# A change to a kernel

A Trainium2 kernel in Tile. Each change is traced through the code before it is run; then its result is given, and at the end why.

## The inputs

From the reference program:

~~~python
D_MODEL = 1024
BATCH = 1
SEQ = 2048
DEPTH = 1
D_PLE = 256
GRID_W = 64
D_SSM = 512
SSM_GROUP = 16
N_SSM_GROUPS = D_SSM // SSM_GROUP
SSM_STATE = 64
DT_MIN = 1e-3
DT_MAX = 1e-1
D_NA = 512
NA_HEADS = 8
NA_HEAD_DIM = D_NA // NA_HEADS
NA_ROWS_MAX = 8
NA_COLS = 16
D_MIX = D_SSM + D_NA
D_IN_PROJ = 2 * D_SSM + 4 * D_NA
EPS = 1e-6
kernel_name = "hybrid_s5_natten_sandwich_ple_encoder"
_drawn_inputs = setup_inputs
def setup_inputs(seed: int = 0) -> dict:
    key = jax.random.key(seed)
    ks = jax.random.split(key, 24)
    f32 = jnp.float32
    G, P, H = N_SSM_GROUPS, SSM_STATE, SSM_GROUP
    nrm = lambda kk, shape, s: jax.random.normal(kk, shape, f32) * s
    n_idx = jnp.arange(P, dtype=f32)
    return {
        "x": nrm(ks[0], (BATCH, SEQ, D_MODEL), 1.0),
        "p": nrm(ks[1], (DEPTH, BATCH, SEQ, D_PLE), 1.0),
        "norm_pre": 1.0 + nrm(ks[2], (DEPTH, D_MODEL), 0.02),
        "norm_post": 1.0 + nrm(ks[3], (DEPTH, D_MODEL), 0.02),
        "w_in": nrm(ks[4], (DEPTH, D_MODEL, D_IN_PROJ), D_MODEL ** -0.5),
        "ssm_a_re": -0.5 + nrm(ks[5], (DEPTH, 2, G, P), 0.01),
        "ssm_a_im": math.pi * n_idx + nrm(ks[6], (DEPTH, 2, G, P), 0.01),
        "ssm_log_dt": jax.random.uniform(ks[7], (DEPTH, 2, G), f32,
                                         minval=math.log(DT_MIN), maxval=math.log(DT_MAX)),
        "ssm_b_re": nrm(ks[8], (DEPTH, 2, G, P, H), H ** -0.5),
        "ssm_b_im": nrm(ks[9], (DEPTH, 2, G, P, H), H ** -0.5),
        "ssm_c_re": nrm(ks[10], (DEPTH, 2, G, H, P), P ** -0.5),
        "ssm_c_im": nrm(ks[11], (DEPTH, 2, G, H, P), P ** -0.5),
        "ssm_d": nrm(ks[12], (DEPTH, G, H), 1.0),
        "w_glu": nrm(ks[13], (DEPTH, D_SSM, D_SSM), D_SSM ** -0.5),
        "b_glu": nrm(ks[14], (DEPTH, D_SSM), 0.01),
        "na_rpb": nrm(ks[15], (DEPTH, NA_HEADS, 2 * NA_ROWS_MAX - 1, 2 * NA_COLS - 1), 0.02),
        "w_out": nrm(ks[16], (DEPTH, D_MIX, D_MODEL), D_MIX ** -0.5),
        "w_ple": nrm(ks[17], (DEPTH, D_PLE, D_MODEL), D_PLE ** -0.5),
        "ple_norm": 1.0 + nrm(ks[18], (DEPTH, D_MODEL), 0.02),
        "w_ple_gate": nrm(ks[19], (DEPTH, D_MODEL, D_MODEL), D_MODEL ** -0.5),
    }
def setup_inputs(seed=0):
    import zlib
    import numpy as np
    out = dict(_drawn_inputs(seed))
    spreads = {}
    factors = {'norm_post': 15.007,
     'ssm_a_re': 200.0,
     'b_glu': 8.0,
     'na_rpb': 8.0,
     'ple_norm': 110.069,
     'ssm_b_re': 2.847,
     'ssm_b_im': 2.842,
     'ssm_c_re': 2.823,
     'ssm_c_im': 2.821}
    for name, (base, spread) in spreads.items():
        noise = np.random.default_rng([zlib.crc32(name.encode()), seed]).standard_normal(out[name].shape)
        drawn = base * np.exp(spread * noise) if base else spread * noise
        out[name] = __import__('jax').numpy.asarray(drawn.astype(out[name].dtype))
    for name, factor in factors.items():
        out[name] = (out[name] * factor).astype(out[name].dtype)
    return out
~~~

## The kernel

This version passes the check below. Parts that the changes do not touch are left out, as marked.

~~~python
import itertools
import math
from contextlib import ExitStack
import numpy as np
import concourse.bass as bass
import concourse.tile as tile
from concourse import mybir
F32 = mybir.dt.float32
F32R = mybir.dt.float32r
I32 = mybir.dt.int32
AF = mybir.ActivationFunctionType
ALU = mybir.AluOpType
PSUM = bass.MemoryType.PSUM
DRAM = bass.MemoryType.DRAM
S = 2048
DM = 1024
KT = DM // 128
G = 32
H = 16
T = 8
FAC = T + 1
OUT = T + 2
CHP = 2 * T + 3
NTAB = CHP + 12
NCH = S // T
GB = 2
NB = G // GB
GD = 2 * GB
EPS = 1e-6
RATE = (10.3, 12.3)
STEPS = 64
AHEAD = 12
REACH = 1
LAG_TURN, LAG_WEIGH = 2, 3
BIG = 1e30
SWAP = [(i + 16) % 32 for i in range(32)]
MAGIC = 12582912.0
TWO_PI = 2.0 * math.pi
def ap_of(t, offset, dims):
    return bass.AP(t.tensor, t.offset + offset, dims)
class Layer:
    def __init__(self, ctx, tc, a):
        self.ctx, self.tc, self.nc, self.a = ctx, tc, tc.nc, a
    def rsqrt_small(self, pool, v, shape, tag):
        nc = self.nc
        r = pool.tile(shape, F32, tag=tag + "r", name=tag + "r")
        t = pool.tile(shape, F32, tag=tag + "t", name=tag + "t")
        i = pool.tile(shape, I32, tag=tag + "i", name=tag + "i")
        nc.vector.tensor_scalar(i, v.bitcast(I32), 1, None, ALU.arith_shift_right)
        nc.vector.tensor_scalar(r.bitcast(I32), i, -1, 0x5F3759DF, ALU.mult, ALU.add)
        for _ in range(3):
            nc.vector.tensor_mul(t, r, r)
            nc.vector.scalar_tensor_tensor(t, t, -0.5, v, ALU.mult, ALU.mult)
            nc.vector.scalar_tensor_tensor(r, t, 1.5, r, ALU.add, ALU.mult)
        return r
    def slot(self, tag, n, shape=(128, 4096), dt=F32):
        return self.xp.tile(list(shape), dt, tag=tag, name=n, bufs={"A": 5, "B": 2, "C": 1}[tag])
    class Ring:
        def __init__(self, slot, off, shape, n):
            self.size = math.prod(shape)
            self.views = [self.shaped(slot[:, off + i * self.size : off + (i + 1) * self.size], shape) for i in range(n)]
            self.at = -1
        @staticmethod
        def shaped(v, shape):
            names = "abcd"[: len(shape)]
            return v.rearrange(f"p ({' '.join(names)}) -> p {' '.join(names)}", **dict(zip(names, shape)))
        def __add__(self, other):
            self.views = self.views + other.views
            return self
        def __call__(self):
            self.at = (self.at + 1) % len(self.views)
            return self.views[self.at]
    def setup(self):
        nc, tc, a, ctx = self.nc, self.tc, self.a, self.ctx
        self.const = ctx.enter_context(tc.tile_pool(name="const", bufs=1))
        self.dram = ctx.enter_context(tc.tile_pool(name="dram", bufs=1, space=DRAM))
        c = self.const
        self.ps = ctx.enter_context(tc.tile_pool(name="ps", bufs=1, space=PSUM))
        self.xp = ctx.enter_context(tc.tile_pool(name="xp", bufs=1))
        self.rp = ctx.enter_context(tc.tile_pool(name="rp", bufs=1))
        self.nbank = -1
        self.ident = c.tile([128, 128], F32, name="ident")
        self.gpre = c.tile([128, KT], F32, name="gpre")
        d = self.dram
        self.u_scr = [d.tile([128, T, NCH], F32, name=f"u_scr{m}") for m in range(4)]
        self.y_scr = [d.tile([4, 128, T, 64], F32, name=f"y_scr{b}") for b in range(4)]
        self.q_scr = [d.tile([128, S], F32, name=f"q_scr{m}") for m in range(4)]
        self.kk_scr = [d.tile([128, S], F32, name=f"kk_scr{m}") for m in range(4)]
        self.v_scr = [d.tile([4, 4, 128, 128], F32, name=f"v_scr{m}") for m in range(4)]
        self.zn_scr = [d.tile([128, 4, 512], F32, name=f"zn_scr{b}") for b in range(4)]
        self.zs_scr = [d.tile([128, 4, 512], F32, name=f"zs_scr{b}") for b in range(4)]
        self.k_scr = [d.tile([H, GB, 240], F32, name=f"k_scr{n}") for n in range(NB)]
        self.tab_scr = d.tile([128, NB, NTAB, 2, GD], F32, name="tab_scr")
        self.ys_scr = [d.tile([128, 4, 512], F32, name=f"ys_scr{b}") for b in range(4)]
        self.yn_scr = [d.tile([128, 4, 512], F32, name=f"yn_scr{b}") for b in range(4)]
        self.o_scr = [d.tile([128, DM], F32, name=f"o_scr{t}") for t in range(16)]
    def load_x(self, b):
        nc, a = self.nc, self.a
        th, tl = ("AA", "AA", "AB", "BC")[b]
        self.xh.append(self.slot(th, f"xh{b}", (128, KT, 512), F32R))
        self.xl.append(self.slot(tl, f"xl{b}", (128, KT, 512), F32R))
        xl, xh = self.xl[b], self.xh[b]
        xt = a["xT"].rearrange("(k p) t -> p k t", p=128)
        for kp in range(KT // 2):
            sl = slice(2 * kp, 2 * kp + 2)
            xr = self.xs.tile([128, 2, 512], F32, tag="xr", name="xr", bufs=3)
            nc.sync.dma_start(xr, xt[:, sl, 512 * b : 512 * b + 512])
            for e in range(2):
                k = 2 * kp + e
                g = self.gpre[:, k : k + 1]
                nc.scalar.activation(xh[:, k, :], xr[:, e, :], AF.Copy, scale=g)
                nc.vector.scalar_tensor_tensor(xl[:, k, :], xr[:, e, :], g, xh.bitcast(F32)[:, k, :], ALU.mult, ALU.subtract)
            yield
    def row_scale(self, b):
        nc = self.nc
        var = self.xs.tile([128, 4], F32, tag="var", name="var", bufs=2)
        for i in range(4):
            t = 512 * b + 128 * i
            xn = self.xs.tile([128, DM], F32, tag="xn", name="xn", bufs=2)
            nc.sync.dma_start(xn, self.a["x"][t : t + 128, :])
            nc.scalar.activation(xn, xn, AF.Square, accum_out=var[:, i : i + 1])
        nc.vector.tensor_scalar(var, var, 1.0 / DM, EPS, ALU.mult, ALU.add)
        r = self.rsqrt_small(self.xs, var, [128, 4], "rx")
        pb = self.ps2("pt")
        for i in range(4):
            nc.tensor.matmul(
                pb[:, 128 * i : 128 * i + 128], r[:, i : i + 1].to_broadcast([128, 128]), self.ident, start=True, stop=True
            )
        nc.scalar.copy(self.rbc[:, 512 * b : 512 * b + 512], pb)
    def w_tiles(self, pool):
        return [pool.tile([128, KT, 128], F32R, tag=t, name=t) for t in ("wh", "wl")]
    def load_half(self, w, col, half, mul=1.0):
        nc = self.nc
        wh, wl = w
        sl = slice(4 * half, 4 * half + 4)
        wr = self.rp.tile([128, 4, 128], F32, tag="raw", name="wr", bufs=2)
        nc.sync.dma_start(wr, self.a["w_in"].rearrange("(k p) c -> p k c", p=128)[:, sl, col : col + 128])
        nc.scalar.mul(wh[:, sl], wr, mul)
        nc.vector.scalar_tensor_tensor(wl[:, sl], wr, mul, wh.bitcast(F32)[:, sl], ALU.mult, ALU.subtract)
    def load_w(self, col, pool=None, mul=1.0):
        w = self.w_tiles(pool or self.wp)
        for half in range(2):
            self.load_half(w, col, half, mul)
        return w
    def dense(self, *args, **kw):
        return self.run_steps(self.dense_steps(*args, **kw))
    @staticmethod
    def run_steps(steps):
        while True:
            try:
                next(steps)
            except StopIteration as e:
                return e.value
    def dense_steps(self, w, b, banks=4, tag=None):
        nc = self.nc
        wh, wl = w
        ps = self.bank(banks) if tag is None else self.tagged(tag)
        n = 0
        for k in range(KT):
            for st, mv in ((wh, self.xh[b]), (wh, self.xl[b]), (wl, self.xh[b])):
                nc.tensor.matmul(ps, st[:, k, :], mv[:, k, :], start=n == 0, stop=n == 3 * KT - 1)
                n += 1
                yield
        return ps
    def bank(self, n=3):
        self.nbank = (self.nbank + 1) % n
        return self.tagged(("pm", "pm", "pm", "pv")[self.nbank])
    def tagged(self, t):
        return self.ps.tile([128, 512], F32, tag=t, name="pd", bufs={"pm": 3, "pv": 1}.get(t, 2))
    def ps2(self, tag):
        return self.ps.tile([128, 512], F32, tag=tag, name="p_" + tag, bufs=2)
    def project(self, col, evac):
        w = self.load_w(col, mul=0.125 if 1024 <= col < 1536 else 1.0)
        for b in range(4):
            evac(b, self.dense(w, b), self.rbc[:, 512 * b : 512 * b + 512])
    def start(self):
        nc, a = self.nc, self.a
        w = [self.w_tiles(self.xs if m == 2 else self.wp) for m in range(3)]
        x = self.load_x(0)
        for half in range(2):
            for m in range(3):
# ... lines 182 to 184 left out
                if m != 1:
                    next(x, None)
        nc.sync.dma_start(self.ident, a["ident"])
        self.ssm_tables()
        for b in range(4):
            if b:
                self.run_steps(self.load_x(b))
            self.row_scale(b)
            ps = [self.dense(w[m], b, tag=("pv", "qk", "qk")[m] if b % 2 else "pm") for m in range(3)]
            for m in range(3):
                self.ev_u(m)(b, ps[m], self.rbc[:, 512 * b : 512 * b + 512])
    def ev_u(self, m):
        def f(b, ps, rb):
            nc = self.nc
            t = self.ev.tile([128, T, 64], F32, tag="ev", name="ev_u")
            nc.vector.tensor_mul(
                t[:, ::-1, :], ps.rearrange("p (c t) -> p t c", t=T), rb.rearrange("p (c t) -> p t c", t=T)
            )
            nc.sync.dma_start(self.u_scr[m][:, :, 64 * b : 64 * b + 64], t)
        return f
    def ev_z(self, scr, m, mul):
        def f(b, ps, rb):
            nc = self.nc
            t = self.ev.tile([128, 512], F32, tag="ev", name="ev_z")
            nc.vector.scalar_tensor_tensor(t, ps, mul, rb, ALU.mult, ALU.mult)
            th = self.ev.tile([128, 512], F32, tag="ev", name="ev_th")
            nc.scalar.activation(th, t, AF.Tanh, scale=0.5 / mul)
            nc.vector.scalar_tensor_tensor(t, th, 1.0, t, ALU.add, ALU.mult)
            nc.sync.dma_start(scr[b][:, m], t)
        return f
    def ev_q(self, m):
        def f(b, ps, rb):
            nc = self.nc
            t = self.ev.tile([128, 512], F32, tag="ev", name="ev_q")
            v = lambda z: z.rearrange("p (r j c) -> p j r c", j=4, c=16)
            nc.vector.tensor_mul(t.rearrange("p (j r c) -> p j r c", j=4, c=16), v(ps), v(rb))
            nc.sync.dma_start(self.q_scr[m][:, 512 * b : 512 * b + 512], t)
        return f
    def rotated(self, t, ps, rb):
        nc = self.nc
        v = lambda x: x.rearrange("p (r c) -> p r c", c=64)
        nc.vector.tensor_mul(v(t)[:, :, 0:56], v(ps)[:, :, 8:64], v(rb)[:, :, 8:64])
        nc.vector.tensor_mul(v(t)[:, :, 56:64], v(ps)[:, :, 0:8], v(rb)[:, :, 0:8])
    def rot_rows(self, b):
        for lo in (0, 4):
            row = (8 * b + lo - 4) % 32
            yield slice(64 * lo, 64 * lo + 256), slice(64 * row, 64 * row + 256)
    def ev_k(self, m):
        def f(b, ps, rb):
            nc = self.nc
            t = self.ev.tile([128, 512], F32, tag="ev", name="ev_k")
            self.rotated(t, ps, rb)
            for s, d in self.rot_rows(b):
                nc.sync.dma_start(self.kk_scr[m][:, d], t[:, s])
        return f
    def ev_v(self, m):
        def f(b, ps, rb):
            nc = self.nc
            t = self.ev.tile([128, 4, 8, 16], F32, tag="ev", name="ev_v")
            n3 = lambda x: x[:, 0:512].rearrange("p (r c) -> p r c", c=64)[:, :, 8:56].rearrange("p r (j c) -> p j r c", c=16)
            w3 = lambda x: ap_of(x, 56, [list(x.ap[0]), [64, 8], [-56, 2], [1, 8]])
            nc.vector.tensor_mul(t[:, 0:3], n3(ps), n3(rb))
            nc.vector.tensor_mul(t[:, 3].rearrange("p r (h c) -> p r h c", h=2), w3(ps), w3(rb))
# ... lines 248 to 250 left out
            vt = self.ev.tile([128, 4, 128], F32, tag="ev", name="ev_vt")
# ... lines 252 to 254 left out
            nc.sync.dma_start(v[b, 0:64], vt[64:128])
        return f
    def ssm_tables(self):
        nc, a = self.nc, self.a
        E, V = nc.gpsimd, nc.vector
        N = 2 * G
        p, c = self.gt, self.st
        def new(tag):
            return p.tile([128, N], F32, tag=tag, name=tag)
        ar, ai, ld = new("ar"), new("ai"), new("ld")
        nc.sync.dma_start(ar, a["a_re"])
        nc.sync.dma_start(ai, a["a_im"])
        nc.sync.dma_start(ld, ap_of(a["log_dt"], 0, [[0, 128], [1, N]]))
        sgn = c.tile([128, 1], F32, name="sgn")
        nc.sync.dma_start(sgn, a["sgn"])
        nsgn = c.tile([128, 1], F32, name="nsgn")
        E.tensor_scalar(nsgn, sgn, -1.0, 1.0, ALU.mult, ALU.mult)
        hpi = c.tile([128, 1], F32, name="hpi")
        E.memset(hpi, math.pi / 2)
        dt, mag, phi, k, t1, t2 = new("dt"), new("mag"), new("phi"), new("kk"), new("t1"), new("t2")
        nc.scalar.activation(dt, ld, AF.Exp)
        E.tensor_mul(t1, dt, ar)
        nc.scalar.activation(mag, t1, AF.Exp)
        E.tensor_mul(phi, dt, ai)
        E.tensor_scalar(k, phi, 1.0 / TWO_PI, MAGIC, ALU.mult, ALU.add)
        E.tensor_scalar(k, k, MAGIC, 1.0, ALU.subtract, ALU.mult)
        c1 = 6.28125
        c2 = float((np.float32(TWO_PI - c1).view(np.int32) & np.int32(-4096)).view(np.float32))
        c3 = float(np.float32(TWO_PI - c1 - c2))
        for cc in (c1, c2, c3):
            E.tensor_scalar(t1, k, -cc, 1.0, ALU.mult, ALU.mult)
            E.tensor_add(phi, phi, t1)
        lim = float(np.float32(3.1415925))
        V.tensor_scalar(phi, phi, lim, -lim, ALU.min, ALU.max)
        sin, cos, ab = new("sin"), new("cos"), new("ab")
        nc.scalar.activation(sin, phi, AF.Sin)
        V.tensor_scalar(ab, phi, -1.0, None, ALU.mult)
        V.tensor_max(ab, ab, phi)
        nc.scalar.activation(cos, ab, AF.Sin, scale=-1.0, bias=hpi)
        tab = self.slot("C", "tab")[:, : NB * NTAB * 2 * GD].rearrange("p (n k r g) -> p n k r g", n=NB, k=NTAB, r=2)
        w = lambda t: t.rearrange("p (n g) -> p n g", n=NB)
        ent = lambda k0, n, ri: tab[:, :, k0 : k0 + n, ri, :]
        one = lambda k0, ri: tab[:, :, k0, ri, :]
        rpt = lambda k0, n, ri: ap_of(tab, (k0 * 2 + ri) * GD, [list(tab.ap[0]), [NTAB * 2 * GD, NB], [0, n], [1, GD]])
        E.memset(one(0, 0), 1.0)
        E.memset(one(0, 1), 0.0)
        E.tensor_mul(one(1, 0), w(mag), w(cos))
        E.tensor_mul(one(1, 1), w(mag), w(sin))
        nre, den = new("nre"), new("den")
        E.tensor_scalar(w(nre), one(1, 0), -1.0, 1.0, ALU.add, ALU.mult)
        E.tensor_mul(den, ar, ar)
        E.tensor_mul(t1, ai, ai)
        E.tensor_add(den, den, t1)
        V.reciprocal(den, den)
        E.tensor_mul(t1, nre, ar)
        E.tensor_mul(w(t2), one(1, 1), w(ai))
        E.tensor_add(t1, t1, t2)
        E.tensor_mul(one(FAC, 0), w(t1), w(den))
        E.tensor_mul(w(t1), one(1, 1), w(ar))
        E.tensor_mul(t2, nre, ai)
        E.tensor_sub(t1, t1, t2)
        E.tensor_mul(t1, t1, den)
        E.tensor_scalar(one(FAC, 1), w(t1), sgn, 1.0, ALU.mult, ALU.mult)
        def cmul(src, by, dst, n):
            t = [p.tile([128, NB, 4, GD], F32, tag=f"cm{i}", name=f"cm{i}")[:, :, 0:n, :] for i in range(4)]
            for o, x, y in zip(t, (0, 1, 0, 1), (0, 1, 1, 0)):
                E.tensor_mul(o, ent(src, n, x), rpt(by, n, y))
            E.tensor_sub(ent(dst, n, 0), t[0], t[1])
            E.tensor_add(ent(dst, n, 1), t[2], t[3])
        for n in (1, 2, 4):
            cmul(1, n, n + 1, n)
        for ri in range(2):
            E.tensor_scalar(one(CHP, ri), one(T, ri), 1.0, 1.0, ALU.mult, ALU.mult)
        for n in (1, 2, 4):
            cmul(CHP, CHP + n - 1, CHP + n, n)
        for n in range(4):
            cmul(CHP + 7 + n, CHP + 7 + n, CHP + 8 + n, 1)
        for k0, n in ((0, 4), (4, 5)):
            E.tensor_scalar(ent(OUT + k0, n, 0), ent(k0, n, 0), nsgn, 1.0, ALU.mult, ALU.mult)
            E.tensor_scalar(ent(OUT + k0, n, 1), ent(k0, n, 1), -1.0, 1.0, ALU.mult, ALU.mult)
        for k0, n in ((0, T + 1), (CHP, 12)):
            E.tensor_scalar(ent(k0, n, 1), ent(k0, n, 1), sgn, 1.0, ALU.mult, ALU.mult)
        nc.sync.dma_start(self.tab_scr, tab)
        self.dcol = c.tile([H, G], F32, name="dcol")
        nc.sync.dma_start(self.dcol, a["ssm_d"])
    def ssm_gen(self, n):
        nc, a, w = self.nc, self.a, self.sw
        E = nc.gpsimd
        tab = w.tile([128, CHP, 2, GD], F32, tag="tab", name="tab", bufs=1)
        nc.sync.dma_start(tab, self.tab_scr[:, n, 0:CHP])
        chp = w.tile([128, NTAB - CHP, 2, GD], F32, tag="chp", name="chp", bufs=2)
        nc.sync.dma_start(chp, self.tab_scr[:, n, CHP:])
        raw = w.tile([128, 4, GD, H], F32, tag="raw", name="raw", bufs=1)
        nc.sync.dma_start(raw, a["bc"][:, n])
        sh = [128, GD, H]
        y1 = w.tile(sh, F32, tag="y1", name="y1", bufs=1)
        y2 = w.tile(sh, F32, tag="y2", name="y2", bufs=1)
        bc = lambda ri: tab[:, FAC, ri, :].unsqueeze(2).to_broadcast(sh)
        E.tensor_mul(y1, raw[:, 0], bc(0))
        E.tensor_mul(y2, raw[:, 1], bc(1))
        E.tensor_add(y1, y1, y2)
        nc.vector.stream_shuffle(y2, y1, SWAP)
        et = w.tile([128, GD, T, H], F32, tag="et", name="et", bufs=1)
        gt = w.tile([128, GD, T + 1, H], F32, tag="gt", name="gt", bufs=2)
        tmp = w.tile([128, GB, T + 1, H], F32, tag="gtmp", name="gtmp", bufs=1)
        def gen(out, x1, x2, d, k0, step, cnt):
            sel = slice(GB * d, GB * d + GB)
            sh4 = [128, GB, cnt, H]
            co = lambda ri: ap_of(tab, k0 * 2 * GD + ri * GD + GB * d,
                                  [list(tab.ap[0]), [1, GB], [step * 2 * GD, cnt], [0, H]])
            o = out[:, sel, 0:cnt, :]
            b4 = lambda x: x[:, sel, :].unsqueeze(2).to_broadcast(sh4)
            t = tmp[:, :, 0:cnt, :]
            E.tensor_mul(o, b4(x1), co(0))
            E.tensor_mul(t, b4(x2), co(1))
            E.tensor_add(o, o, t)
        gen(et, y1, y2, 0, 0, 1, T)
        gen(et, y1, y2, 1, T - 1, -1, T)
        gen(gt, raw[:, 2], raw[:, 3], 0, OUT, 1, T + 1)
        gen(gt, raw[:, 2], raw[:, 3], 1, OUT + T, -1, T + 1)
        pw = self.ps2("qk")
        for i in range(GD):
            nc.tensor.transpose(pw[:, 128 * i : 128 * i + 128], et[:, i].rearrange("p t h -> p (t h)"), self.ident)
        win = w.tile([128, GD, 128], F32, tag="win", name="win", bufs=2)
        nc.scalar.copy(win, pw.rearrange("p (g s) -> p g s", g=GD))
        pk = self.ps2("qk")
        kal = w.tile([H, GB, 240], F32, tag="kal", name="kal", bufs=1)
        for g in range(GB):
            pg = pk[0:H, 240 * g : 240 * g + 240]
            nc.tensor.matmul(pg[:, 0:128], y1[:, GB + g, :], gt[:, GB + g, 1:, :].rearrange("p t h -> p (t h)"),
                             start=g == 0, stop=False, skip_group_check=True)
            nc.tensor.matmul(pg[:, 112:240], y1[:, g, :], gt[:, g, :T, :].rearrange("p t h -> p (t h)"),
                             start=False, stop=g == GB - 1, skip_group_check=True)
        nc.scalar.copy(kal, pk[0:H, 0 : 240 * GB].rearrange("p (g x) -> p g x", g=GB))
        for g in range(GB):
            col = GB * n + g
            nc.vector.scalar_tensor_tensor(kal[:, g, 112:128], self.ident[0:H, 0:H], self.dcol[:, col : col + 1],
                                           kal[:, g, 112:128], ALU.mult, ALU.add)
        m = w.tile([128, GB, 128], F32, tag="m", name="m", bufs=2)
        nc.sync.dma_start(self.k_scr[n], kal)
        nc.sync.dma_start(m, ap_of(self.k_scr[n], 0, [[16, T], [GB * 240, H], [240, GB], [1, 128]]))
        return chp, win, gt, m
    def ssm_batch(self, n, chp, win, gt, m):
        nc, w = self.nc, self.sw
        V = nc.vector
        LB, NBK = 8, NCH // 8
        u = w.tile([128, GB, NCH], F32, tag="u", name="u", bufs=2)
        for g in range(GB):
            gg = GB * n + g
            nc.sync.dma_start(u[:, g, :], self.u_scr[gg // 8][16 * (gg % 8) : 16 * (gg % 8) + 16].rearrange("h t c -> t h c"))
        x = w.tile([128, GD, NCH + 1], F32, tag="x", name="x", bufs=2)
        nc.gpsimd.memset(x[:, :, 0:1], 0.0)
        rev = lambda t, base: ap_of(t, base + NCH - 1, [list(t.ap[0]), [-1, NCH]])
        for d in range(2):
            pv = self.ps2("pt")
            for g in range(GB):
                mv = u[:, g, :] if d == 0 else rev(u, g * NCH)
                nc.tensor.matmul(pv[:, NCH * g : NCH * g + NCH], win[:, GB * d + g, :], mv, start=True, stop=True)
            nc.scalar.copy(x[:, GB * d : GB * d + GB, 1:], pv.rearrange("p (g c) -> p g c", g=GB))
        xb = x[:, :, 1:].rearrange("p g (b j) -> p g b j", j=LB)
        sh = [128, GD, NBK]
        def axpy(src, dst, idx, nb):
            s2 = [128, GD, nb]
            sw = w.tile(sh, F32, tag="sw", name="sw", bufs=2)[:, :, 0:nb]
            t1 = w.tile(sh, F32, tag="t1", name="t1", bufs=2)[:, :, 0:nb]
            t2 = w.tile(sh, F32, tag="t2", name="t2", bufs=2)[:, :, 0:nb]
            V.stream_shuffle(sw, src, SWAP)
            V.tensor_mul(t1, src, chp[:, idx, 0, :].unsqueeze(2).to_broadcast(s2))
            V.tensor_mul(t2, sw, chp[:, idx, 1, :].unsqueeze(2).to_broadcast(s2))
            V.tensor_add(t1, t1, t2)
            V.tensor_add(dst, dst, t1)
        for j in range(1, LB):
            axpy(xb[:, :, :, j - 1], xb[:, :, :, j], 0, NBK)
        car = w.tile(sh, F32, tag="car", name="car", bufs=1)
        V.tensor_copy(car, xb[:, :, :, LB - 1])
        for k in range(5):
            dd = 1 << k
            axpy(car[:, :, 0 : NBK - dd], car[:, :, dd:], 7 + k, NBK - dd)
        scar = w.tile(sh, F32, tag="scar", name="scar", bufs=1)
        V.stream_shuffle(scar, car, SWAP)
        for gi in range(GD):
            ta = w.tile([128, NBK - 1, LB], F32, tag="ta", name="ta", bufs=2)
            tb = w.tile([128, NBK - 1, LB], F32, tag="tb", name="tb", bufs=1)
            for o, cc, ri in ((ta, car, 0), (tb, scar, 1)):
                nc.gpsimd.tensor_mul(
                    o,
                    cc[:, gi, 0 : NBK - 1].unsqueeze(2).to_broadcast([128, NBK - 1, LB]),
                    ap_of(chp, ri * GD + gi, [list(chp.ap[0]), [0, NBK - 1], [2 * GD, LB]]),
                )
            nc.gpsimd.tensor_add(ta, ta, tb)
            V.tensor_add(xb[:, gi, 1:, :], xb[:, gi, 1:, :], ta)
        py = self.ps2("qk")
        for g in range(GB):
            o = py[:, NCH * g : NCH * g + NCH]
            nc.tensor.matmul(o, m[:, g, :], u[:, g, :], start=True, stop=False)
            nc.tensor.matmul(o, gt[:, g, 1:, :].rearrange("p t h -> p (t h)"), x[:, g, 0:NCH], start=False, stop=False)
            nc.tensor.matmul(o, gt[:, GB + g, :T, :].rearrange("p t h -> p (t h)"), rev(x, (GB + g) * (NCH + 1)),
                             start=False, stop=True)
        y = w.tile([128, GB, NCH], F32, tag="y", name="y", bufs=1)
# ... lines 454 to 461 left out
    def phase1(self):
        tc, nc = self.tc, self.nc
        self.es1 = es = ExitStack()
        P = lambda name, bufs, **kw: es.enter_context(tc.tile_pool(name=name, bufs=bufs, **kw))
        self.st = P("st", 1)
        self.rbc = self.st.tile([128, S], F32, name="rbc")
        self.wp = P("wp", 2)
        self.ev = P("ev", 3)
        with tc.tile_pool(name="xs", bufs=1) as self.xs, tc.tile_pool(name="gt", bufs=1) as self.gt:
            self.xh, self.xl = [], []
            self.start()
        jobs = [(384, self.ev_u(3))]
        for c, ev in ((1024, self.ev_q), (1536, self.ev_k), (2048, self.ev_v)):
            jobs += [(c + 128 * m, ev(m)) for m in range(4)]
        jobs += [(2560 + 128 * m, self.ev_z(self.zn_scr, m, 0.5)) for m in range(4)]
        jobs.append((512, self.ev_z(self.zs_scr, 0, 0.25)))
        with tc.tile_pool(name="sw", bufs=1) as self.sw:
            for n in range(len(jobs)):
                if n < NB:
                    self.ssm_batch(n, *self.ssm_gen(n))
                self.project(*jobs[n])
        self.rt = self.ctx.enter_context(tc.tile_pool(name="rt", bufs=1, side="right"))
        tail = P("tail", 1)
        ws = [self.load_w(512 + 128 * m, tail if m == 3 else None) for m in range(1, 4)]
        self.tail = [(w, self.ev_z(self.zs_scr, m + 1, 0.25)) for m, w in enumerate(ws)]
        for b in range(2):
            for _ in self.zs(b):
                pass
    def zs(self, b):
        for w, ev in self.tail:
            ps = yield from self.dense_steps(w, b, 3)
            ev(b, ps, self.rbc[:, 512 * b : 512 * b + 512])
    def glu_weights(self):
        nc, a = self.nc, self.a
        w = self.slot("B", "glu_w").bitcast(F32R)
        self.wgh, self.wgl = (w[:, o : o + 2048].rearrange("p (k c) -> p k c", k=4) for o in (0, 2048))
        for k in range(4):
            wr = self.rp.tile([128, 512], F32, tag="raw", name="raw", bufs=2)
# ... lines 500 to 502 left out
        bg = self.const.tile([128, 4], F32, name="bg")
        nc.sync.dma_start(bg, a["b_glu"])
        self.bgh = self.const.tile([128, 4], F32, name="bgh")
        nc.vector.tensor_scalar(self.bgh, bg, 0.5, None, ALU.mult)
    def glu_buffers(self):
        x = self.slot("A", "glu_x")
        self.g_set = [x[:, o : o + 1024].rearrange("p (k c) -> p k c", k=4) for o in (0, 1024, 2048)]
    def glu(self, b):
        nc, p = self.nc, self.mp
        zs = [p.tile([128, 2, 512], F32, tag="o", name="zs", bufs=2) for _ in range(2)]
        for e in range(2):
            nc.sync.dma_start(zs[e], self.zs_scr[b][:, 2 * e : 2 * e + 2])
        for t in (0, 4):
            if t:
                g = p.tile([128, 4, 256], F32, tag="y", name="g", bufs=2)
                gh, gl = (p.tile([128, 4, 256], F32R, tag=n, name="g" + n, bufs=2) for n in ("yh", "yl"))
            else:
                g, gh, gl = self.g_set
                gh, gl = gh.bitcast(F32R), gl.bitcast(F32R)
# ... lines 522 to 525 left out
            for e in range(2):
                ge = g[:, 2 * e : 2 * e + 2].rearrange("p m (t c) -> p m t c", t=4)
                nc.gpsimd.tensor_mul(v[e], v[e], ge)
            for m in range(4):
                ps = self.bank()[:, 0:256]
# ... lines 531 to 537 left out
                th = p.tile([128, 256], F32, tag="th", name="th", bufs=4)
                nc.scalar.activation(th, ps, AF.Tanh, scale=0.5, bias=self.bgh[:, m : m + 1])
                vm = v[m // 2][:, m % 2]
                nc.vector.scalar_tensor_tensor(vm, th.rearrange("p (t c) -> p t c", t=4), 1.0, vm, ALU.add, ALU.mult)
        for e in range(2):
            nc.sync.dma_start(self.ys_scr[b][:, 2 * e : 2 * e + 2], zs[e])
    def na_buffers(self):
        R = self.Ring
        s1, s2, s3, s4 = (self.slot("A", f"na{n}") for n in range(4))
        s5 = self.rt.tile([128, 4096], F32, tag="P", name="na4", bufs=1)
        s6 = self.rt.tile([128, 4096], F32, tag="D", name="na5", bufs=1)
        self.b_bm = R(s1, 0, (2, 3, 512), 1) + R(s2, 0, (2, 3, 512), 1)
        self.b_q, self.b_y = R(s1, 3072, (512,), 2), R(s2, 3072, (512,), 2)
        self.b_k, self.b_v = R(s3, 0, (1024,), 2), R(s3, 2048, (8, 128), 2)
        self.b_s, self.b_zn = R(s4, 0, (512,), 6), R(s4, 3072, (512,), 2)
        self.b_pt = R(s5, 0, (2048,), 2) + R(s6, 0, (2048,), 2)
    def na_units(self):
        nc, a = self.nc, self.a
        unit = 0
        for blocks in ((1, 2), (3, 0)):
            for hp in range(4):
                kind = None
                for n, i in enumerate(blocks):
                    it = (0, 1, 1, 2)[i]
# ... lines 562 to 574 left out
                    def done(po, zn=zn, hp=hp, i=i, n=n):
                        y = self.b_y()
                        t4 = lambda x: x.rearrange("p (r j c) -> p j r c", j=4, c=16)
                        nc.vector.tensor_mul(t4(y), po.rearrange("p (j r c) -> p j r c", j=4, c=16), t4(zn))
                        nc.sync.dma_start(self.yn_scr[i][:, hp], y)
                        self.attended += n
                    yield js, q, k, v, bm, done
    def scores(self, j, q, k, bm):
# ... lines 583 to 590 left out
        for par in range(2):
            s = self.b_s()
            mn, sm, rs = (c.tile([128, 1], F32, tag=t, name=t, bufs=8) for t in ("mn", "sm", "rs"))
# ... lines 594 to 600 left out
    def turn(self, j, ss, pts):
        nc = self.nc
        for s, pT in zip(ss, pts):
            pt = self.ps2("pt")
            for n in range(4):
                mm = nc.tensor.transpose(pt[:, 128 * n : 128 * n + 128], s[:, 128 * n : 128 * n + 128], self.ident)
            base, step = ((j - 1) * 512 + 128, 512 if j == 3 else 384) if j else (0, 1536)
            nc.scalar.copy(ap_of(pT, base, [list(pT.ap[0]), [step, 2], [256, 2], [1, 128]]),
                           pt.rearrange("p (j i q) -> p j i q", j=2, i=2))
        self.turned.append(mm)
    def weigh(self, po, jk, v, pts, first, last):
        for rb in range(2):
            for par in range(2):
                own = slice(64 * par, 64 * par + 64)
                pw = po[own]
                o = ap_of(pw, 128 * jk % 384, [list(pw.ap[0]), [384 if jk == 3 else 128, 2], [1, 128]])
                c = 512 * jk + 256 * rb
                self.nc.tensor.matmul(o, v[:, 4 * rb + jk, own], pts[par][:, c : c + 256],
                                      start=first and rb == 0, stop=last and rb == 1, skip_group_check=True)
    def attention(self, fill):
        units = self.na_units()
        st = {}
        for t in range(STEPS + LAG_WEIGH):
# ... lines 624 to 630 left out
            if t >= LAG_WEIGH:
                n = (t - LAG_WEIGH) % 4
                (_, _, _, v, _, done), j, _, pp = st.pop(t - LAG_WEIGH)
                if n == 0:
                    po = self.ps.tile([128, 512], F32, tag="pv", name="po", bufs=1)
# ... lines 636 to 645 left out
    def split_rows(self, src, k, h, l):
        nc = self.nc
        for e in range(2):
            sl = slice(512 * e, 512 * e + 512)
            r = self.rp.tile([128, 512], F32, tag="raw", name="raw", bufs=2)
            nc.sync.dma_start(r, src[128 * k : 128 * k + 128, sl])
            nc.scalar.copy(h[:, sl], r)
            nc.vector.tensor_sub(l[:, sl], r, h.bitcast(F32)[:, sl])
    def out_weights(self, src, slots):
        hs, ls = [], []
        for k2, t in enumerate(slots):
            t = t.bitcast(F32R)
            for e in range(2):
                h, l = (t[:, DM * n : DM * n + DM] for n in (2 * e, 2 * e + 1))
                self.split_rows(src, 2 * k2 + e, h, l)
                hs.append(h)
                ls.append(l)
        return hs, ls
    def mm_tok(self, ps, xh, xl, wh, wl, halves=((0, 1),)):
        nc = self.nc
        nk = len(wh)
        for es, k in itertools.product(halves, range(nk)):
            for n, (st, mv) in enumerate(((xh, wh), (xh, wl), (xl, wh))):
                for e in es:
                    nc.tensor.matmul(ps[e], st[:, k, :], mv[k][:, 512 * e : 512 * e + 512],
                                     start=k == 0 and n == 0, stop=k == nk - 1 and n == 2)
                    yield
    def rstd_rows(self, srcs, junk, tag, mul=None):
# ... lines 674 to 676 left out
        ss = p.tile([128, n], F32, tag=tag + "ss", name=tag + "ss", bufs=2)
        for e, src in enumerate(srcs):
            nc.scalar.activation(junk[:, w * e : w * e + w], src, AF.Square, accum_out=ss[:, e : e + 1])
        var = p.tile([128, 1], F32, tag=tag + "var", name=tag + "var", bufs=2)
# ... lines 681 to 687 left out
    def mix_tile(self, t, banks):
        nc, a, p = self.nc, self.a, self.mp
        i, c = t // 4, 128 * (t % 4)
        y = p.tile([128, KT, 128], F32, tag="y", name="y", bufs=2)
        for n, scr in enumerate((self.ys_scr[i], self.yn_scr[i])):
            nc.sync.dma_start(y[:, 4 * n : 4 * n + 4], scr[:, :, c : c + 128])
        yh = p.tile([128, KT, 128], F32R, tag="yh", name="yh", bufs=2)
        yl = p.tile([128, KT, 128], F32R, tag="yl", name="yl", bufs=2)
# ... lines 696 to 699 left out
        o = p.tile([128, DM], F32, tag="o", name="o", bufs=2)
# ... lines 701 to 703 left out
    def beside(self, order):
# ... lines 705 to 710 left out
        self.mp = self.ctx.enter_context(tc.tile_pool(name="mp", bufs=1, reuse_waits="tile"))
        for b in (1, 2, 3, 0):
            yield from self.glu(b)
        self.npost = self.mp.tile([128, DM], F32, name="npost")
# ... lines 715 to 721 left out
    def phase23(self):
        tc, nc, a = self.tc, self.nc, self.a
        R = self.Ring
# ... lines 725 to 728 left out
        def fill(t):
            due[0] += RATE[0 if t < STEPS // 2 else 1] / 3
            while due[0] >= 1:
                due[0] -= 1
                after = self.scored[max(t - REACH, 0)] if t < STEPS else self.turned[min(t - LAG_TURN - 1, STEPS - 1)]
                with tc.issue_after(after.ins):
                    next(beside, None)
# ... lines 736 to 742 left out
        pw = self.out_weights(a["w_ple"], [self.rt.tile([128, 4096], F32, tag="P", name="wp", bufs=1)])
        for t in order[8:]:
            self.run_steps(self.mix_tile(t, 4))
        s0 = self.rt.tile([128, 4096], F32, tag="D", name="p3", bufs=1)
# ... lines 747 to 757 left out
    def ple_in(self, t):
# ... lines 759 to 761 left out
        xt = p.tile([128, DM], F32, tag="y", name="xt", bufs=2)
        nc.sync.dma_start(h1, self.o_scr[t])
        pr = self.e_pr()
        ph, pl = (p.tile([128, 2, 128], F32R, tag="th", name=n, bufs=4) for n in ("ph", "pl"))
# ... lines 766 to 768 left out
        hh, hl = (p.tile([128, KT, 128], F32R, tag=n, name=n, bufs=2) for n in ("yh", "yl"))
# ... lines 770 to 804 left out
    def run(self):
        self.setup()
        self.phase1()
        self.phase23()
IN_ORDER = ["x", "xT", "pT", "gpre", "npost", "plen", "w_in", "w_glu", "b_glu", "w_out", "w_ple", "w_gate",
# ... lines 810 to 828 left out
    def gdo(v):
        v = v.reshape(2, NB, GB, *v.shape[2:])
        return np.swapaxes(v, 0, 1).reshape(2 * G, *v.shape[3:])
# ... lines 832 to 847 left out
def kernel(**inputs):
# ... lines 849 to 853 left out
    for k in IN_ORDER:
        a[k] = nc.dram_tensor(f"in_{k}_dram", arrays[k].shape, mybir.dt.from_np(arrays[k].dtype), kind="ExternalInput").ap()
    a["out"] = nc.dram_tensor("out_0_dram", (S, DM), F32, kind="ExternalOutput").ap()
# ... lines 857 to 861 left out
~~~

## The check

Each version is built for the chip and then run in the instruction-level simulator with its race detector on. The run must end, and the outputs must be finite and agree with the reference within bounds. A version can fail by a data race, a semaphore race, a deadlock, NaN or inf, wrong values, a read of memory that it has not written, or a refusal by the build. The simulator fills memory that was never written with NaN and refuses most reads of bytes that still belong to an earlier tile. Tile gives a tile its slot at its first write; tiles of one tag take their slots in the order in which the code first writes them, while other ready work may be reordered; a deadlock over slots is found when the kernel is built. The race detector takes semaphore waits and drains, with what follows from them, as order. Queue order serves between TensorE's matmuls and transposes, except in the row-tile case below; on another engine it does not order a compute instruction's write after an earlier compute instruction's read, whatever the distance. It also counts as data races, when nothing orders them, two engines on one PSUM bank and 32-partition quadrant, reads included; two matmuls from different row tiles of one tiling mode into one bank and quadrant; and two Pool instructions in which different Q7 cores both read or both write the same 16 partitions, the cores being counted from each operand's start partition. A wait on an engine's compute instruction covers its earlier compute instructions. Most reads of SBUF or PSUM bytes last written under another tensor's name are refused, padding included.

## Change 1, to the kernel above

~~~diff
--- before.py
+++ after.py
@@ -19,10 +19,11 @@
 H = 16
 T = 8
 FAC = T + 1
-OUT = T + 2
-CHP = 2 * T + 3
-NTAB = CHP + 12
+NTAB = T + 2
 NCH = S // T
+NPR = NCH // 2
+FINE, COARSE = 16, NPR // 16
+NROT = FINE + COARSE + 1
 GB = 2
 NB = G // GB
 GD = 2 * GB
@@ -91,6 +92,7 @@
         self.zs_scr = [d.tile([128, 4, 512], F32, name=f"zs_scr{b}") for b in range(4)]
         self.k_scr = [d.tile([H, GB, 240], F32, name=f"k_scr{n}") for n in range(NB)]
         self.tab_scr = d.tile([128, NB, NTAB, 2, GD], F32, name="tab_scr")
+        self.rot_scr = d.tile([128, NB, 2, GD, NROT], F32, name="rot_scr")
         self.ys_scr = [d.tile([128, 4, 512], F32, name=f"ys_scr{b}") for b in range(4)]
         self.yn_scr = [d.tile([128, 4, 512], F32, name=f"yn_scr{b}") for b in range(4)]
         self.o_scr = [d.tile([128, DM], F32, name=f"o_scr{t}") for t in range(16)]
@@ -275,6 +277,9 @@
         nc.scalar.activation(dt, ld, AF.Exp)
         E.tensor_mul(t1, dt, ar)
         nc.scalar.activation(mag, t1, AF.Exp)
+        rot = self.slot("C", "rot")[:, : NB * 2 * GD * NROT].rearrange("p (n r g k) -> p n r g k", n=NB, r=2, g=GD)
+        w = lambda t: t.rearrange("p (n g) -> p n g", n=NB)
+        nc.scalar.activation(rot[:, :, 0, :, NROT - 1], w(t1), AF.Exp, scale=2.0 * T)
         E.tensor_mul(phi, dt, ai)
         E.tensor_scalar(k, phi, 1.0 / TWO_PI, MAGIC, ALU.mult, ALU.add)
         E.tensor_scalar(k, k, MAGIC, 1.0, ALU.subtract, ALU.mult)
@@ -291,8 +296,7 @@
         V.tensor_scalar(ab, phi, -1.0, None, ALU.mult)
         V.tensor_max(ab, ab, phi)
         nc.scalar.activation(cos, ab, AF.Sin, scale=-1.0, bias=hpi)
-        tab = self.slot("C", "tab")[:, : NB * NTAB * 2 * GD].rearrange("p (n k r g) -> p n k r g", n=NB, k=NTAB, r=2)
-        w = lambda t: t.rearrange("p (n g) -> p n g", n=NB)
+        tab = p.tile([128, NB, NTAB, 2, GD], F32, tag="tab", name="tab")
         ent = lambda k0, n, ri: tab[:, :, k0 : k0 + n, ri, :]
         one = lambda k0, ri: tab[:, :, k0, ri, :]
         rpt = lambda k0, n, ri: ap_of(tab, (k0 * 2 + ri) * GD, [list(tab.ap[0]), [NTAB * 2 * GD, NB], [0, n], [1, GD]])
@@ -315,35 +319,45 @@
         E.tensor_sub(t1, t1, t2)
         E.tensor_mul(t1, t1, den)
         E.tensor_scalar(one(FAC, 1), w(t1), sgn, 1.0, ALU.mult, ALU.mult)
-        def cmul(src, by, dst, n):
+        def cmul(src, by, dst, n, ent, rpt):
             t = [p.tile([128, NB, 4, GD], F32, tag=f"cm{i}", name=f"cm{i}")[:, :, 0:n, :] for i in range(4)]
             for o, x, y in zip(t, (0, 1, 0, 1), (0, 1, 1, 0)):
                 E.tensor_mul(o, ent(src, n, x), rpt(by, n, y))
             E.tensor_sub(ent(dst, n, 0), t[0], t[1])
             E.tensor_add(ent(dst, n, 1), t[2], t[3])
         for n in (1, 2, 4):
-            cmul(1, n, n + 1, n)
-        for ri in range(2):
-            E.tensor_scalar(one(CHP, ri), one(T, ri), 1.0, 1.0, ALU.mult, ALU.mult)
+            cmul(1, n, n + 1, n, ent, rpt)
+        E.tensor_scalar(ent(0, T + 1, 1), ent(0, T + 1, 1), sgn, 1.0, ALU.mult, ALU.mult)
+        nc.sync.dma_start(self.tab_scr, tab)
+        rent = lambda k0, n, ri: rot[:, :, ri, :, k0 : k0 + n].rearrange("p n g k -> p n k g")
+        rrpt = lambda k0, n, ri: ap_of(rot, ri * GD * NROT + k0,
+                                       [list(rot.ap[0]), [2 * GD * NROT, NB], [0, n], [NROT, GD]])
+        for k in (0, FINE):
+            E.memset(rot[:, :, 0, :, k], 1.0)
+            E.memset(rot[:, :, 1, :, k], 0.0)
+        for ri, x in enumerate((cos, sin)):
+            E.tensor_scalar(rot[:, :, ri, :, 1], w(x), 1.0, 1.0, ALU.mult, ALU.mult)
+        for n in range(4):
+            cmul(1, 1, 1, 1, rent, rrpt)
         for n in (1, 2, 4):
-            cmul(CHP, CHP + n - 1, CHP + n, n)
-        for n in range(4):
-            cmul(CHP + 7 + n, CHP + 7 + n, CHP + 8 + n, 1)
-        for k0, n in ((0, 4), (4, 5)):
-            E.tensor_scalar(ent(OUT + k0, n, 0), ent(k0, n, 0), nsgn, 1.0, ALU.mult, ALU.mult)
-            E.tensor_scalar(ent(OUT + k0, n, 1), ent(k0, n, 1), -1.0, 1.0, ALU.mult, ALU.mult)
-        for k0, n in ((0, T + 1), (CHP, 12)):
-            E.tensor_scalar(ent(k0, n, 1), ent(k0, n, 1), sgn, 1.0, ALU.mult, ALU.mult)
-        nc.sync.dma_start(self.tab_scr, tab)
+            cmul(1, n, n + 1, n, rent, rrpt)
+        cmul(1, 8, 9, 4, rent, rrpt)
+        cmul(5, 8, 13, 3, rent, rrpt)
+        cmul(8, 8, FINE + 1, 1, rent, rrpt)
+        for n in (1, 2, 4):
+            cmul(FINE + 1, FINE + n, FINE + n + 1, min(n, COARSE - 1 - n), rent, rrpt)
+        E.tensor_scalar(rot[:, :, 1, :, :], rot[:, :, 1, :, :], sgn, 1.0, ALU.mult, ALU.mult)
+        nc.sync.dma_start(self.rot_scr, rot)
+        self.nsgn = nsgn
         self.dcol = c.tile([H, G], F32, name="dcol")
         nc.sync.dma_start(self.dcol, a["ssm_d"])
     def ssm_gen(self, n):
         nc, a, w = self.nc, self.a, self.sw
         E = nc.gpsimd
-        tab = w.tile([128, CHP, 2, GD], F32, tag="tab", name="tab", bufs=1)
-        nc.sync.dma_start(tab, self.tab_scr[:, n, 0:CHP])
-        chp = w.tile([128, NTAB - CHP, 2, GD], F32, tag="chp", name="chp", bufs=2)
-        nc.sync.dma_start(chp, self.tab_scr[:, n, CHP:])
+        tab = w.tile([128, NTAB, 2, GD], F32, tag="tab", name="tab", bufs=2)
+        nc.sync.dma_start(tab, self.tab_scr[:, n])
+        rt = w.tile([128, 2, GD, NROT], F32, tag="rt", name="rt", bufs=2)
+        nc.sync.dma_start(rt, self.rot_scr[:, n])
         raw = w.tile([128, 4, GD, H], F32, tag="raw", name="raw", bufs=1)
         nc.sync.dma_start(raw, a["bc"][:, n])
         sh = [128, GD, H]
@@ -354,6 +368,7 @@
         E.tensor_mul(y2, raw[:, 1], bc(1))
         E.tensor_add(y1, y1, y2)
         nc.vector.stream_shuffle(y2, y1, SWAP)
+        E.tensor_scalar(raw[:, 2:4], raw[:, 2:4], self.nsgn, 1.0, ALU.mult, ALU.mult)
         et = w.tile([128, GD, T, H], F32, tag="et", name="et", bufs=1)
         gt = w.tile([128, GD, T + 1, H], F32, tag="gt", name="gt", bufs=2)
         tmp = w.tile([128, GB, T + 1, H], F32, tag="gtmp", name="gtmp", bufs=1)
@@ -370,15 +385,25 @@
             E.tensor_add(o, o, t)
         gen(et, y1, y2, 0, 0, 1, T)
         gen(et, y1, y2, 1, T - 1, -1, T)
-        gen(gt, raw[:, 2], raw[:, 3], 0, OUT, 1, T + 1)
-        gen(gt, raw[:, 2], raw[:, 3], 1, OUT + T, -1, T + 1)
+        gen(gt, raw[:, 2], raw[:, 3], 0, 0, 1, T + 1)
+        gen(gt, raw[:, 2], raw[:, 3], 1, T, -1, T + 1)
+        ru = w.tile([128, 2, GD, COARSE, FINE], F32, tag="ru", name="ru", bufs=2)
+        rt2 = w.tile([128, GD, COARSE, FINE], F32, tag="gtmp", name="rt2", bufs=1)
+        fine = lambda ri: rt[:, ri, :, 0:FINE].unsqueeze(2).to_broadcast([128, GD, COARSE, FINE])
+        coarse = lambda ri: rt[:, ri, :, FINE : FINE + COARSE].unsqueeze(3).to_broadcast([128, GD, COARSE, FINE])
+        E.tensor_mul(ru[:, 0], coarse(0), fine(0))
+        E.tensor_mul(rt2, coarse(1), fine(1))
+        E.tensor_sub(ru[:, 0], ru[:, 0], rt2)
+        E.tensor_mul(ru[:, 1], coarse(0), fine(1))
+        E.tensor_mul(rt2, coarse(1), fine(0))
+        E.tensor_add(ru[:, 1], ru[:, 1], rt2)
         pw = self.ps2("qk")
         for i in range(GD):
             nc.tensor.transpose(pw[:, 128 * i : 128 * i + 128], et[:, i].rearrange("p t h -> p (t h)"), self.ident)
         win = w.tile([128, GD, 128], F32, tag="win", name="win", bufs=2)
         nc.scalar.copy(win, pw.rearrange("p (g s) -> p g s", g=GD))
         pk = self.ps2("qk")
-        kal = w.tile([H, GB, 240], F32, tag="kal", name="kal", bufs=1)
+        kal = self.ev.tile([H, GB, 240], F32, tag="ev", name="kal")
         for g in range(GB):
             pg = pk[0:H, 240 * g : 240 * g + 240]
             nc.tensor.matmul(pg[:, 0:128], y1[:, GB + g, :], gt[:, GB + g, 1:, :].rearrange("p t h -> p (t h)"),
@@ -393,11 +418,10 @@
         m = w.tile([128, GB, 128], F32, tag="m", name="m", bufs=2)
         nc.sync.dma_start(self.k_scr[n], kal)
         nc.sync.dma_start(m, ap_of(self.k_scr[n], 0, [[16, T], [GB * 240, H], [240, GB], [1, 128]]))
-        return chp, win, gt, m
-    def ssm_batch(self, n, chp, win, gt, m):
+        return tab, rt, ru, win, gt, m
+    def ssm_batch(self, n, tab, rt, ru, win, gt, m):
         nc, w = self.nc, self.sw
         V = nc.vector
-        LB, NBK = 8, NCH // 8
         u = w.tile([128, GB, NCH], F32, tag="u", name="u", bufs=2)
         for g in range(GB):
             gg = GB * n + g
@@ -411,38 +435,25 @@
                 mv = u[:, g, :] if d == 0 else rev(u, g * NCH)
                 nc.tensor.matmul(pv[:, NCH * g : NCH * g + NCH], win[:, GB * d + g, :], mv, start=True, stop=True)
             nc.scalar.copy(x[:, GB * d : GB * d + GB, 1:], pv.rearrange("p (g c) -> p g c", g=GB))
-        xb = x[:, :, 1:].rearrange("p g (b j) -> p g b j", j=LB)
-        sh = [128, GD, NBK]
-        def axpy(src, dst, idx, nb):
-            s2 = [128, GD, nb]
-            sw = w.tile(sh, F32, tag="sw", name="sw", bufs=2)[:, :, 0:nb]
-            t1 = w.tile(sh, F32, tag="t1", name="t1", bufs=2)[:, :, 0:nb]
-            t2 = w.tile(sh, F32, tag="t2", name="t2", bufs=2)[:, :, 0:nb]
+        xe = x[:, :, 1:].rearrange("p g (k e) -> p e g k", e=2)
+        one, two = xe[:, 0], xe[:, 1]
+        f3 = lambda z: z.rearrange("p g a b -> p g (a b)")
+        new = lambda tag: w.tile([128, GD, NPR], F32, tag=tag, name=tag, bufs=1)
+        def times(src, re, im, op, n=NPR, out=None):
+            sw, t = new("sw")[:, :, 0:n], new("t")[:, :, 0:n] if out is None else out
             V.stream_shuffle(sw, src, SWAP)
-            V.tensor_mul(t1, src, chp[:, idx, 0, :].unsqueeze(2).to_broadcast(s2))
-            V.tensor_mul(t2, sw, chp[:, idx, 1, :].unsqueeze(2).to_broadcast(s2))
-            V.tensor_add(t1, t1, t2)
-            V.tensor_add(dst, dst, t1)
-        for j in range(1, LB):
-            axpy(xb[:, :, :, j - 1], xb[:, :, :, j], 0, NBK)
-        car = w.tile(sh, F32, tag="car", name="car", bufs=1)
-        V.tensor_copy(car, xb[:, :, :, LB - 1])
-        for k in range(5):
-            dd = 1 << k
-            axpy(car[:, :, 0 : NBK - dd], car[:, :, dd:], 7 + k, NBK - dd)
-        scar = w.tile(sh, F32, tag="scar", name="scar", bufs=1)
-        V.stream_shuffle(scar, car, SWAP)
-        for gi in range(GD):
-            ta = w.tile([128, NBK - 1, LB], F32, tag="ta", name="ta", bufs=2)
-            tb = w.tile([128, NBK - 1, LB], F32, tag="tb", name="tb", bufs=1)
-            for o, cc, ri in ((ta, car, 0), (tb, scar, 1)):
-                nc.gpsimd.tensor_mul(
-                    o,
-                    cc[:, gi, 0 : NBK - 1].unsqueeze(2).to_broadcast([128, NBK - 1, LB]),
-                    ap_of(chp, ri * GD + gi, [list(chp.ap[0]), [0, NBK - 1], [2 * GD, LB]]),
-                )
-            nc.gpsimd.tensor_add(ta, ta, tb)
-            V.tensor_add(xb[:, gi, 1:, :], xb[:, gi, 1:, :], ta)
+            V.tensor_mul(t, src, re)
+            V.tensor_mul(sw, sw, im)
+            V.tensor_tensor(t, t, sw, op)
+            return t
+        step = lambda ri, n: tab[:, T, ri, :].unsqueeze(2).to_broadcast([128, GD, n])
+        V.tensor_add(two, two, times(one, step(0, NPR), step(1, NPR), ALU.add))
+        v = times(two, f3(ru[:, 0]), f3(ru[:, 1]), ALU.subtract)
+        for i in range(GD):
+            V.tensor_tensor_scan(v[:, i], rt[:, 0, i, NROT - 1 : NROT].to_broadcast([128, NPR]), v[:, i], 0.0, ALU.mult, ALU.add)
+        times(v, f3(ru[:, 0]), f3(ru[:, 1]), ALU.add, out=two)
+        nx = NPR - 1
+        V.tensor_add(one[:, :, 1:], one[:, :, 1:], times(two[:, :, 0:nx], step(0, nx), step(1, nx), ALU.add, nx))
         py = self.ps2("qk")
         for g in range(GB):
             o = py[:, NCH * g : NCH * g + NCH]
~~~

### Trace

1. The diff, in order.
   - Constants: OUT and CHP go; NTAB = 10, NPR = 128, FINE = 16, COARSE = 8, NROT = 25.
   - `rot_scr`: new DRAM tile [128,16,2,4,25].
   - `ssm_tables`: `rot` takes slot "C" and gets a decay entry from ScalarE. `tab` moves to pool `gt`. `cmul` takes its accessors as arguments. Rotation powers are built on Pool, then one sign multiply and one DMA.
   - `ssm_gen`: `tab` and `rt` are loaded with bufs=2; `raw[:, 2:4]` is scaled by `nsgn`. `ru` is new, `rt2` shares tag "gtmp", and `kal` moves to `ev`.
   - `ssm_batch`: the blocked carry scan becomes pairs, a rotation, `tensor_tensor_scan`, a rotation back and an odd fix-up. Tags "sw" and "t" have bufs=1.

2. Size of `rot`: 16·2·4·25 = 3200 floats, under the 4096 of slot "C". The next user of "C" is `xl[3]` ("BC"[1]), written in `load_x(3)` after `ssm_tables` in program order. Tile makes it wait for the release of `rot`, whose readers finish with the DMA to `rot_scr`. No cycle appears.

3. SBUF while `xs` and `gt` are open, in bytes per partition.
   - xp 8·16384 = 131072; const 1376; rp 4096; st 8192+32·3+128 = 8416; wp 16384; ev 6144.
   - xs 8192+12288+8192+160 = 28832; gt 14·256+4·1024+5120 = 12800.
   - The sum is 209120, against about 208 KiB. That fits from the printed tiles.

4. SBUF while `sw` is open. The outer pools hold 167488, so about 45,400 remain.
   - tab 640, rt 1600, raw 1024, y1 and y2 512, et 2048, gt 4608, gtmp max(1152, 2048) = 2048, ru 8192.
   - win 4096, m 2048, u 4096, x 2·4128 = 8256, sw 2048, t 2048, y 2048.
   - The sum is 45312, leaving under 200. `kal` needs 1920 of the 2048-byte "ev" slot. It fits by what is printed; lines 454 to 461 are left out.

5. Is the new `tab` fully written? Entries 0 and 1 come from memset and mul, 2 to 8 from `cmul(1, n, n + 1, n, ent, rpt)` with n = 1, 2, 4, and FAC = 9 from its two lines. All ten have both parts, so `nc.sync.dma_start(self.tab_scr, tab)` reads only written bytes.

6. The rotation powers, with k as the last index of `rot`.
   - k = 0 and k = 16: memset, both parts. k = 1: cos and sin, then four in-place squarings give 16θ. The four products go into cm0 to cm3 before the destination is written, so in-place use is sound.
   - n = 1 writes k = 2, n = 2 writes 3 and 4, n = 4 writes 5 to 8. `cmul(1, 8, 9, 4, ...)` writes 9 to 12, `cmul(5, 8, 13, 3, ...)` 13 to 15, and `cmul(8, 8, FINE + 1, 1, ...)` 17.
   - Coarse: n = 1 writes 18; n = 2 writes 19 and 20; n = 4 has min(4, 3) = 3 and writes 21 to 23.
   - k = 24 = NROT − 1: only `nc.scalar.activation(rot[:, :, 0, :, NROT - 1], w(t1), AF.Exp, scale=2.0 * T)`, which is real part, index 0.

7. Who writes `rot[:, :, 1, :, 24]`? No memset, `cmul` or copy reaches it. The highest imaginary index written is 23.

8. Who reads it? `E.tensor_scalar(rot[:, :, 1, :, :], rot[:, :, 1, :, :], sgn, 1.0, ALU.mult, ALU.mult)` takes k = 0 to 24, so all 16·4 elements at k = 24 are read on every partition. Could earlier contents stand there? `rot` is the first tile of slot "C": `load_x(0)` uses "AA", and `xl[3]` comes later. By the printed lines those bytes have had no writer, so the simulator holds NaN there. The product is NaN and is stored back. `nc.sync.dma_start(self.rot_scr, rot)` then carries it to DRAM, and every `rt` load brings it in.

9. Does that NaN reach an output? `fine` reads k = 0 to 15, `coarse` 16 to 23, and the scan `rt[:, 0, i, NROT - 1 : NROT]`, the real part. The lanes at imaginary 24 are dead, so output values would not show it. The read itself is still of memory the version has not written, which the check counts as a failure.

10. Sign handling. Formerly OUT held re·nsgn and −im. Now `tab` holds re and im·sgn while raw carries nsgn, giving re·nsgn and im·sgn·nsgn = −im. The products are equal. The scaling of `raw` precedes the `gt` gens and touches only rows 2 and 3; `y1` and `y2` use rows 0 and 1.

11. The pair scan. `two += λ^8·one` makes two_k the input of pair k. Rotating by the conjugate (ALU.subtract), scanning with exp(16·dt·a_re) and rotating back gives the λ^16 recurrence. Then one_{k+1} += λ^8·two_k for 127 pairs. With a_re near −100 and dt from 0.001 to 0.1, the decay runs from about e^−1.6 to e^−160, the latter underflowing to 0, which is finite.

12. Slots "sw" and "t". In the third `times` call `out=two`, so the conditional skips `new("t")` and `v` stays live. The fourth call's "t" waits on readers of `v` already issued before it. "gtmp" passes from `tmp` to `rt2` after the last `gen`. No cycle over slots follows.

13. Engine legality. The new Pool operands are all SBUF or DRAM-loaded tiles; the Trainium skill's page on PSUM bars GpSimd from PSUM, and none is used. VectorE pairs start at partition 0, so their quadrants match. The data exchange across engines is ordered by Tile's semaphores.

14. Weighing. Space, slots, signs and recurrence hold on the printed lines. One certain fault remains, on every schedule: the Pool sign multiply reads imaginary entry 24, written by nobody. It is met in `ssm_tables`, before any later phase. The class is a read of unwritten memory, with NaN on the way as its other face. The forecast is failure by that read.

Verdict before the run: it reads memory that it has not written, or goes out of bounds (chance of passing: 8 in 100).

### Result

The version read memory that it had not written, or went out of bounds.

~~~text
RuntimeError: Attempt to read data for sbuf tensor rot_236 (id: 39) accessed memory that's partially uninitialized
~~~

## Trying a fix

Steps 6 to 8 found this fault. The tensor `rot_236` in the message is the `rot` tile of slot "C", and "partially uninitialized" fits its imaginary entry 24, which the `sgn` multiply reads and the DMA into `rot_scr` would read too. A memset of that entry serves both readers.

~~~diff
--- before.py
+++ after.py
@@ -336,4 +336,5 @@
             E.memset(rot[:, :, 0, :, k], 1.0)
             E.memset(rot[:, :, 1, :, k], 0.0)
+        E.memset(rot[:, :, 1, :, NROT - 1], 0.0)
         for ri, x in enumerate((cos, sin)):
             E.tensor_scalar(rot[:, :, ri, :, 1], w(x), 1.0, 1.0, ALU.mult, ALU.mult)
~~~

Entries 0 to 23 have both parts and entry 24 its real part already, so the memset completes all 25 before the multiply and the whole-tile DMA. It takes no space and touches bytes disjoint from the decay that ScalarE writes. What may still show is a later fault in code the first run never reached: the in-place scan, or the accuracy of rotations raised to high powers. These weigh moderately. Chance of passing: 84 in 100.

The patched version passed the check.

The run confirms that the memset closes the read fault and that the space, the in-place scan and the rotation accuracy pass for these inputs; the patched version was not run on a chip. It cures the fault: the multiply and the DMA now read written bytes. The results stay as they were, and no part of the change is given up. Clearing the whole imaginary part before the powers are built would also serve, with more written than needed.

## Why change 1 failed

The deciding rule comes from the check: most reads of memory that the version has not written fail, this multiply's among them, whether or not the value is used later. Before the change every entry of `tab` had both parts written, and the sign multiply ran over `((0, T + 1), (CHP, 12))`, ranges complete in both. The new table packs a decay that has a real part alone.

By the code, a chip would multiply leftover bytes in lanes that nothing uses, so only the checker objects (not run on a chip).

The trace in hindsight. Steps 6 to 8 decided it and hold. The NaN that step 8 carries on to DRAM and into every `rt` load was not seen, because the run stopped with an error at a read of `rot`. The recount agrees: 3200 floats in `rot`, min(4, 3) = 3 on the last coarse trip, 209120 bytes against about 208 KiB in the first space sum, and 45312 of about 45,400 in the second.

The first run reached the simulator, which supports the space sums and the absence of a slot deadlock. The patched version, differing by one memset, bears out the signs of step 10 and the recurrence of step 11 for these inputs. Step 10 took `sgn` as plus or minus one, set in host lines that are left out. Step 4 rested partly on left-out lines of `ssm_batch`.

To carry over. When a table packs an extra column for one part only, list the columns written for each part separately, and compare them with every whole-range operation or DMA over the table, even where the unwritten column is never used afterwards.
